# A change to a kernel

A Trainium2 kernel in raw Bass. Each change is traced through the code before it is run; then its result is given, and at the end why.

## The inputs

From the reference program:

~~~python
D_MODEL = 1024
BATCH = 1
SEQ = 512
DEPTH = 2
ROPE_THETA = 500000.0
NORM_EPS = 1e-6
Q_BLOCK = 128
MLA_HEADS = 8
MLA_NOPE_DIM = 64
MLA_ROPE_DIM = 32
MLA_QK_DIM = MLA_NOPE_DIM + MLA_ROPE_DIM
MLA_V_DIM = 64
MLA_Q_RANK = 384
MLA_KV_RANK = 256
CONV_CH = 512
CONV_WIDTH = 31
NSA_HEADS = 8
NSA_KV_GROUPS = 2
NSA_HEAD_DIM = 64
NSA_ROPE_DIM = NSA_HEAD_DIM // 4
NSA_N_BRANCH = 3
CMP_BLOCK = 32
CMP_STRIDE = 16
CMP_HIDDEN = 128
SLC_BLOCK = 64
SLC_TOP_N = 16
WINDOW = 512
NSA_Q_BLOCK = 64
FORCED_BLOCK_SCORE = 1e6
N_MIXERS = 3
D_FF = 4 * D_MODEL
IN_SPLITS = (
    MLA_Q_RANK,
    MLA_KV_RANK,
    MLA_ROPE_DIM,
    2 * CONV_CH,
    NSA_HEADS * NSA_HEAD_DIM,
    2 * NSA_N_BRANCH * NSA_KV_GROUPS * NSA_HEAD_DIM,
    NSA_N_BRANCH * NSA_HEADS,
    N_MIXERS * D_MODEL,
)
D_IN = sum(IN_SPLITS)
SPLIT_IDX = tuple(int(v) for v in np.cumsum(IN_SPLITS)[:-1])
CHUNK = 64
HEAD_DIM = 64
H_SPARSE = 8
H_FOX = 8
H_IDX = 8
D_IDX = 64
TOPK_MAX = 256
D_FF_2 = 2816
def setup_inputs(seed=0):
    out = dict(first_inputs(seed))
    for name, value in second_inputs(seed + 1).items():
        if name != "x":
            out[name + "_2"] = value
    return out
def setup_inputs(seed=0):
    import zlib
    import numpy as np
    out = dict(_drawn_inputs(seed))
    spreads = {}
    factors = {'g_mix': 6.67,
     'g_cq': 8.0,
     'g_ckv': 8.0,
     'g_q_mla': 8.0,
     'g_k_mla': 8.0,
     'b_glu': 8.0,
     'b_dw': 8.0,
     'g_conv_ln': 7.523,
     'b_conv_ln': 8.0,
     'b_conv_out': 8.0,
     'pe_cmp_k': 8.0,
     'pe_cmp_v': 4.383,
     'g_q_nsa': 8.0,
     'g_k_nsa': 8.0,
     'g_ffn': 3.004,
     'mod_b_2': 3.553,
     'norm1_g_2': 5.742,
     'norm2_g_2': 4.446,
     'conv_b_2': 8.0,
     'final_g_2': 2.706}
    for name, (base, spread) in spreads.items():
        noise = np.random.default_rng([zlib.crc32(name.encode()), seed]).standard_normal(out[name].shape)
        drawn = base * np.exp(spread * noise) if base else spread * noise
        out[name] = jnp.asarray(drawn.astype(out[name].dtype))
    for name, factor in factors.items():
        out[name] = (out[name] * factor).astype(out[name].dtype)
    return out
~~~

## The kernel

This version passes the check below. Parts that the changes do not touch are left out, as marked.

~~~python
from collections import namedtuple
from contextlib import ExitStack, contextmanager, nullcontext
import numpy as np
import concourse.bass as bass
from concourse import mybir
F32 = mybir.dt.float32
F32R = mybir.dt.float32r
BF16 = mybir.dt.bfloat16
I32 = mybir.dt.int32
ALU = mybir.AluOpType
ACT = mybir.ActivationFunctionType
AX = mybir.AxisListType.X
P = 128
T = 512
TT = T // P
D = 1024
KD = D // P
DEPTH = 2
EPS = 1e-6
NEG = -1e30
NH, DH = 8, 64
# ... lines 22 to 30 left out
RING = 4
CHUNK = 8 * P
# ... lines 33 to 80 left out
    for n, after in zip(numbers, numbers[1:] + [None]):
# ... lines 82 to 85 left out
    for ctx, _ in m.used:
# ... lines 87 to 96 left out
            def _(pool):
                clear_used(pool, m)
# ... lines 99 to 105 left out
def stage(m, names):
    with nullcontext() if m.chain else chain(m):
        block, live = m.chain
        ctx = ExitStack()
        m.named += 1
        sems = [ctx.enter_context(m.nc.semaphore(f"{s}_{m.parity}_{m.named}")) for s in names.split()]
        live.append((ctx, sems))
        yield block, sems
def recycle(m, passed, keep):
    block, live = m.chain
# ... lines 116 to 119 left out
    def _(pool):
        pool.wait_ge(*passed)
        clear_all(pool, sems)
        pool.sem_inc(m.recycled, 1)
    @block.sync
    def _(sp):
        sp.wait_ge(m.recycled, m.used_again)
    @block.scalar
    def _(act):
        act.wait_ge(m.recycled, m.used_again)
    @block.tensor
    def _(pe):
        pe.wait_ge(m.recycled, m.used_again)
    @block.vector
    def _(dve):
        dve.wait_ge(m.recycled, m.used_again)
    for ctx, _ in old:
# ... lines 137 to 146 left out
            def _(pool):
                clear_used(pool, m)
# ... lines 149 to 170 left out
def load_ahead_loop(sp, m, base, done, iters, body, beside=None):
    with loop(sp, iters) as i:
        for j in range(body):
# ... lines 174 to 176 left out
            sp.dma_start(slab(m, base + j), m.wstream[m.layer * m.per_layer + i * body + (m.stream_base + base + j + RING)])\
                .then_inc(m.landed[(base + j) % RING], 16)
def weights_hi(act, m, base, i, j, body, chunk_done, hi_ready, at=None, after=None):
# ... lines 180 to 190 left out
    m.nc.scalar.activation(m.w_hi[:, j % 2, :], slab(m, base + at), ACT.Copy).then_inc(hi_ready, 1)
def high_ahead(act, m, base, count, chunk_done=None, split=None):
    wait_chunk(act, m, base + count)
    if chunk_done:
        split = count if split is None else split
        act.wait_ge(chunk_done, split + split % 2)
    m.nc.scalar.activation(m.w_hi[:, 0, :], slab(m, base + count), ACT.Copy).then_inc(m.high_ready_ahead, 1)
    m.highs += 1
    m.high_made, m.high_by = chunk_flat(m, base + count), (m.high_ready_ahead, m.highs)
def low_ahead(pool, m, base, count, made):
    pool.wait_ge(m.high_ready_ahead, m.highs + 1)
    m.nc.gpsimd.tensor_tensor(m.w_lo[:, 0, :], slab(m, base + count), m.w_hi[:, 0, :].bitcast(F32), ALU.subtract).then_inc(made, 1)
    m.low_made, m.low_by = chunk_flat(m, base + count), (made, 1)
def weights_lo(pool, m, base, i, j, body, hi_ready, lo_ready, at=None):
# ... lines 205 to 210 left out
    m.nc.gpsimd.tensor_tensor(m.w_lo[:, j % 2, :], slab(m, base + (j if at is None else at)), m.w_hi[:, j % 2, :].bitcast(F32), ALU.subtract)\
# ... lines 212 to 218 left out
        for j in range(body):
            weights_lo(pool, m, base, i, j, body, hi_ready, lo_ready)
def split_hi(m, k, tile):
    return m.nc.scalar.activation(m.a_hi[:, k, :], tile, ACT.Copy)
# ... lines 223 to 229 stand in the diff
            m.nc.scalar.activation(m.a_hi[:, k, :], source(k), ACT.Identity, bias=make[1](k)).then_inc(src_hi, 1)
        else:
# ... lines 232 to 241 stand in the diff
        else:
            split_lo(m, k, source(k)).then_inc(src_lo, 1)
def unit_tile(w, u):
    return w[:, u * P:(u + 1) * P]
def keep_busy(m, bank, count):
    for _ in range(count):
        m.nc.tensor.matmul(m.ps[:, bank, 0:2 * P], m.con("ident", P), m.con("ident", 2 * P), start=True, stop=True)
def split_pass(pe, m, base, i, j, body, bank, hi_ready, lo_ready, p, fresh=None):
    w_hi, w_lo = m.w_hi[:, j % 2, :], m.w_lo[:, j % 2, :]
    hi_hi, hi_lo, lo_hi = (w_hi, m.a_hi, hi_ready), (w_hi, m.a_lo, None), (w_lo, m.a_hi, lo_ready)
# ... lines 252 to 257 left out
        mm = m.nc.tensor.matmul(bank, unit_tile(w, k), a[:, k, :], start=(p == 0 and k == 0), stop=(p == 2 and k == KD - 1))
    return mm
def first_products(pe, m, banks, hi_ready, lo_ready, src_hi, src_lo, chunk_done, after=After(), middle=None, lag=0):
    a_hi, a_lo = m.a_hi, m.a_lo
# ... lines 262 to 266 left out
    if lag:
# ... lines 268 to 276 left out
        for n in range(KD + lag):
            if n < KD:
                pe.wait_ge(src_lo, n + 1)
# ... lines 280 to 290 left out
        product(0, m.w_hi, a_hi, k, start=(n == 0))
# ... lines 292 to 296 left out
        product(1, m.w_hi, a_hi, k, start=(n == 0))
# ... lines 298 to 301 left out
        mm = product(0, m.w_hi, a_lo, k, stop=(n == KD - 1))
# ... lines 303 to 307 left out
        mm = product(1, m.w_lo, a_hi, k, stop=(n == KD - 1))
    mm.then_inc(chunk_done, 1)
def last_products(pe, m, j, count, bank, hi_ready, lo_ready, released, chunk_done):
    w_hi, w_lo = m.w_hi[:, j % 2, :], m.w_lo[:, j % 2, :]
# ... lines 312 to 317 left out
def split_products(pe, m, base, i, j, body, bank, hi_ready, lo_ready, fresh=None):
    for p in range(3):
        mm = split_pass(pe, m, base, i, j, body, bank, hi_ready, lo_ready, p, fresh)
# ... lines 321 to 331 left out
def turn_bank(m, dve, out, bank, mask, sems, n, scale=1.0):
# ... lines 333 to 341 left out
class Beside:
    NAMES = "fill_done fill_hi fill_lo fill_out"
# ... lines 344 to 346 left out
        self.done, self.hi_ready, self.lo_ready, self.out = sems
# ... lines 348 to 424 left out
def linear_stage(m, base, body, evac, source, extra="", sync_side=None, beside=None, tail=None, beside_act=None, after=After(), leave=False):
    assert body % RING == 0
    nc = m.nc
    with stage(m, "chunk_done hi_ready lo_ready src_hi src_lo evaced squared added released " + extra) as (block, (
            chunk_done, hi_ready, lo_ready, src_hi, src_lo, evaced, squared, added, released, *side)):
        sq = m.p.rearrange("p (k t) -> p k t", t=T)
        order = after.order or range(KD)
        last = body - 1
        @block.sync
        def _(sp):
            take(sp, after.slots_read)
            load_ahead_loop(sp, m, base, lo_ready, 1, body, beside=sync_side and (lambda i, j: sync_side(sp, i, j, *side)))
        @block.gpsimd
        def _(pool):
            weights_lo_loop(pool, m, base, hi_ready, lo_ready, 1, body)
            weights_lo(pool, m, base, 1, 0, body, hi_ready, lo_ready, body)
            m.low_made, m.low_by = chunk_flat(m, base + body), (lo_ready, body + 1)
        @block.tensor
        def _(pe):
            pe.sem_inc(chunk_done, 1)
            first_products(pe, m, (m.ps[:, 0, :], m.ps[:, 1, :]), hi_ready, lo_ready, src_hi, src_lo, chunk_done, after, after.pe_tail)
            for g in range(2, last if leave else body):
                if after.freed:
                    take(pe, after.freed(g))
                split_products(pe, m, base, 0, g, body, m.ps[:, g, :], hi_ready, lo_ready).then_inc(chunk_done, 1)
            if leave:
                if after.freed:
                    take(pe, after.freed(last))
                last_products(pe, m, last, body, m.ps[:, last, :], hi_ready, lo_ready, released, chunk_done)
                return
            pe.wait_ge(evaced, 2)
            tail[0](pe, *side)
        def square(act, g):
            act.wait_ge(evaced, g + 1)
            nc.scalar.activation(sq[:, g, :], m.x[:, g, :], ACT.Square).then_inc(squared, 1)
        @block.scalar
        def _(act):
# ... lines 462 to 467 left out
            for g in range(body):
                weights_hi(act, m, base, 0, g + 1, body, chunk_done, hi_ready, after=after)
                if beside_act:
                    beside_act(act, g, *side)
                if g == 0:
# ... lines 473 to 480 stand in the diff
            dve.wait_ge(squared, k + 1)
            if k > 1:
                dve.wait_ge(added, k - 1)
            nc.vector.tensor_tensor(sq[:, 0, :], sq[:, 0, :], sq[:, k, :], ALU.add).then_inc(added, 1)
        def evacuate(dve, g):
            dve.wait_ge(chunk_done, g + 2)
            evac(m.ps[:, g, :], g).then_inc(evaced, 1)
            if beside:
                beside(dve, g, *side)
        def low(dve, n):
            dve.wait_ge(src_hi, n + 1)
            split_lo(m, order[n], source(order[n])).then_inc(src_lo, 1)
        @block.vector
        def _(dve):
            for n in range(2):
                low(dve, n)
            if after.dve_tail:
                after.dve_tail(dve)
            for n in range(2, KD):
                low(dve, n)
            if after.dve_end:
                after.dve_end(dve)
            take(dve, after.all_ready)
            for g in range(last):
                evacuate(dve, g)
                if g > 1:
                    add_square(dve, g - 1)
            if leave:
                return
            evacuate(dve, last)
            tail[1](dve, *side)
# ... lines 512 to 522 left out
def down_stage(m, base, blocks, update, run=None, after=After()):
# ... lines 524 to 528 left out
    sq = m.p.rearrange("p (k t) -> p k t", t=T)
    hidden = lambda k: m.hidden[:, k, :]
    with stage(m, "chunk_done hi_ready lo_ready src_hi src_lo mod_added updated squared added finished "
# ... lines 532 to 555 left out
        def _(pool):
            weights_lo_loop(pool, m, base, hi_ready, lo_ready, turns, 4)
            for j in range(2 * rest):
                weights_lo(pool, m, base, turns, j, 4, hi_ready, lo_ready)
            low_ahead(pool, m, base, 2 * blocks, low_made)
# ... lines 561 to 588 left out
        def _(pe):
            pe.sem_inc(chunk_done, 1)
            products(pe, 0, 0, True, False)
            products(pe, 0, 1, False, False)
            with pe.Fori(1, turns - (1 - rest)) as i:
                for h in range(2):
                    products(pe, i, h, False, False)
            if rest:
                products(pe, turns, 0, False, True)
            else:
                products(pe, turns - 1, 0, False, False)
                products(pe, turns - 1, 1, False, True)
        @block.scalar
        def _(act):
# ... lines 603 to 626 left out
                block_(i, 0, True)
                block_(i, 1, True)
            if rest:
                block_(turns, 0, False)
# ... lines 631 to 642 stand in the diff
                for k in range(2):
                    dve.wait_ge(src_hi, i * 4 + 2 * h + k + 1)
                    split_lo(m, 2 * h + k, hidden(i * 4 + 2 * h + k)).then_inc(src_lo, 1)
            def add_square(k):
                dve.wait_ge(squared, k + 1)
                if k > 1:
                    dve.wait_ge(added, k - 1)
                nc.vector.tensor_tensor(sq[:, 0, :], sq[:, 0, :], sq[:, k, :], ALU.add).then_inc(added, 1)
# ... lines 651 to 681 left out
                    add_square(n - 1)
        return After(finished=(chunk_done, 2 * blocks + 1), ready=lambda k: (squared, k + 1), total=(added, KD - 3),
                     updated=lambda k: (updated, k + 1))
def refined_rsqrt(m, dve, step, done, v, root, out, tmp):
# ... lines 686 to 698 stand in the diff
        pe.wait_ge(*ready)
        for t in range(TT):
            mm = m.nc.tensor.matmul(m.ps[:, bank, t:t + 1], tile[:, t * P:(t + 1) * P], m.ones[:, 0:1],
                                    start=(n == 0 and t == 0), stop=(n == last and t == TT - 1))
    return mm
# ... lines 704 to 736 stand in the diff
            for c in range(2, RING):
# ... lines 738 to 770 stand in the diff
def cast_masks(m, dve):
    dve.wait_ge(m.loaded, 48)
    m.nc.vector.tensor_copy(m.ident_bf, m.ident).then_inc(m.cast, 1)
    m.nc.vector.tensor_copy(m.causal_bf, m.pt[:, T:T + P]).then_inc(m.cast, 1)
# ... lines 775 to 784 stand in the diff
                sp.wait_ge(*after.updated(0))
                sp.dma_start(m.par[:, 0:NPAR], params[m.layer]).then_inc(params_loaded, 16)
            for k in range(KD if dst else 0):
                sp.wait_ge(made, k + 1)
                sp.dma_start(m.outT.rearrange("(k p) t -> p k t", p=P)[:, k, :], dst(k)).then_inc(m.stored, 16)
            if dst:
                sp.wait_ge(m.stored, 16 * KD)
        @block.scalar
        def _(act):
            act.wait_ge(summed, 1)
            roots(m, act, root, var, rooted)
        @block.tensor
        def _(pe):
            pe.wait_ge(*after.updated(2))
            if modulate:
                over_partitions(m, (m.mod_accs[:, 0, :], m.mod_accs[:, 1, :]), 1).then_inc(mod_summed, 1)
            else:
                keep_busy(m, 2, 2)
# ... lines 803 to 809 stand in the diff
                dve.wait_ge(params_loaded, 16)
            if modulate:
                dve.wait_ge(mod_summed, 1)
                add_modulation_bias(m, 0, 2, m.ps[:, 1, 0:2 * KD]).then_inc(mod_biased, 1)
                dve.wait_ge(mod_biased, 1)
# ... lines 815 to 822 stand in the diff
            for k in range(KD if dst else 0):
# ... lines 824 to 830 stand in the diff
PT_BANKS = ((3, ((0, 0),)), (4, ((1, 0), (3, 384))), (5, ((2, 0),)))
PT_AT = {0: 0, 1: 512, 3: 896, 2: 1024}
PT_SPAN = {3: (0, 512), 4: (512, 512), 5: (1024, 256)}
def in_turn(pool, cut, made):
    made.then_inc(cut[0], 1)
# ... lines 836 to 847 left out
def attention_stage(m, nb, terms, values, masks, causal, out, totals, column, gates=(), base=0, taps=None, late=None, heads=NH, leave=False):
    nc = m.nc
    NU = heads * nb
    prob, pt, low, side = m.prob, m.pt_hi, m.pt_lo, m.o_side
    mx = m.small[:, 0:8]
    with stage(m, "masked scores maxed exped transposed hi_out lo_out pv_done side_out o_out multiplied tapped cut " + Beside.NAMES) as (block, (
# ... lines 854 to 858 left out
        def _(sp):
            for u in range(NU):
                if u % 3 == 1:
                    fill.load(sp, u // 3)
# ... lines 863 to 992 left out
        def _(pool):
            nc.gpsimd.memset(causal[:, 0:T - P], 0.0).then_inc(masked, 1)
            nc.gpsimd.tensor_copy(causal[:, T - P:T], m.causal_bf).then_inc(masked, 1)
            done = 0
            for n in range(2 * len(gates)):
                fill.low(pool, n)
                if n == 1 and late:
                    pool.wait_ge(fill.lo_ready, n + 1)
                    late[2](pool, cut)
                if taps and n >= 2:
                    upto = TAPS_LATE * (n - 1) // (2 * len(gates) - 2)
                    pool_taps(m, pool, multiplied, tapped, taps, taps + done, taps + upto)
                    done = upto
        return After(finished=(fill.done, len(gates) + 1), all_ready=(fill.out, len(gates)), total=(tapped, TAPS_LATE) if taps else None,
                     freed=lambda n: (o_out, NU) if n == 6 else (fill.out, len(gates)) if n == 7 else None, slots_read=(pv_done, NU))
def merge_stage(m, base, branches, after, parked=False, modulate=False):
    nc = m.nc
    NB = len(branches)
    with stage(m, "chunk_done hi_ready lo_ready src_hi src_lo gated added unparked mod_added mod_summed mod_biased first_done "
# ... lines 1012 to 1015 left out
        def _(sp):
            take(sp, after.slots_read)
            for j in range(4 * NB):
                for n in later[j + (j > 0):j + 2]:
                    load_modulation(m, sp, n, REST_MERGE[0], mod_added)
                load_ahead(sp, m, base + j, lo_ready, j + 1)
                if parked and j == 9:
                    sp.wait_ge(src_lo, 4 * NB)
                    sp.dma_start(m.x, m.parked).then_inc(unparked, 16)
        @block.gpsimd
        def _(pool):
            weights_lo_loop(pool, m, base, hi_ready, lo_ready, NB, 4)
            low_ahead(pool, m, base, 4 * NB, low_made)
# ... lines 1029 to 1102 left out
        def last(dve, n, done, count):
# ... lines 1104 to 1185 left out
def head_norm_stage(m, gates):
    nc = m.nc
    COLS, ROOTS = 8 + 8 + 12 + 1 + 8, 29
    table = (m.pt[:, at:at + TT * COLS] for at in (0, 160, 320))
    by_token = lambda a, w: a.rearrange("p (t c) -> p t c", c=w)
    var, rstd, tmp = (by_token(a, COLS) for a in table)
# ... lines 1192 to 1209 left out
        def _(sp):
            for j in range(len(gates)):
                fill.load(sp, j)
        @block.gpsimd
        def _(pool):
            for n in range(2 * len(gates)):
                fill.low(pool, n)
# ... lines 1217 to 1305 left out
def split_terms(m, slot):
    w_hi, w_lo = m.w_hi[:, slot, :], m.w_lo[:, slot, :]
# ... lines 1308 to 1320 left out
def first_front_stage(m, source, make, after):
# ... lines 1322 to 1329 left out
    bank = lambda n: m.ps[:, BANK[n % 3], :]
# ... lines 1331 to 1338 left out
    with stage(m, "chunk_done hi_ready lo_ready made src_hi src_lo slab_done parked sig_done halved keys_shifted values_shifted cleared "
# ... lines 1340 to 1349 left out
        def _(sp):
            if after.updated:
                sp.wait_ge(*after.updated(KD - 1))
            sp.dma_start(m.parked, m.x).then_inc(parked, 16)
            slabs = 0
            for c, chunk in enumerate(FIRST_FRONT):
                if chunk in number:
                    load_ahead(sp, m, base + c, lo_ready, number[chunk] + 1)
                else:
                    slabs += 1
                    load_ahead(sp, m, base + c, slab_done, slabs)
            sp.wait_ge(parked, 16)
# ... lines 1362 to 1382 left out
        def _(pe):
# ... lines 1384 to 1482 left out
            def unit(u):
# ... lines 1484 to 1486 left out
                w_hi, w_lo = m.w_hi[:, n % 2, :], m.w_lo[:, n % 2, :]
# ... lines 1488 to 1621 left out
        def _(dve):
# ... lines 1623 to 1637 left out
            def rotary_key(n):
                rows = slice(64, 96)
                b, key = bank(n)[rows, :], m.krope[rows, :]
                gain = m.param("gk_rope", 1)[rows]
# ... lines 1642 to 1650 left out
            def turn(n, k):
                dve.wait_ge(squared, k + 1)
                gain = m.param("gq_nsa" if k < 4 else "gk_nsa", 1)
# ... lines 1654 to 1803 left out
        def _(sp):
            for j in range(len(gates)):
                fill.load(sp, j)
# ... lines 1807 to 1920 left out
class Shares:
    NAMES = "cleared weighed packed turned rows_out picked spread_done normed"
    COLS, LOW = P, 64
    def __init__(self, m, totals, units, targets, sems):
        self.m, self.totals, self.units, self.targets, self.count = m, totals, units, targets, len(targets)
        self.cleared, self.weighed, self.packed, self.turned, self.rows_out, self.picked, self.spread_done, self.normed = sems
        self.banks = m.ps[:, 5, :], m.ps[:, 6, :]
        self.table, self.rows, self.picks = m.share_table, m.r(m.share_rows), m.r(m.share_picks)[:, 0:P * len(targets)]
    def pack(self, dve, gates=None):
# ... lines 1930 to 1933 left out
        done = 1
        if gates is not None:
# ... lines 1936 to 1939 left out
            done = 3
# ... lines 1941 to 1973 left out
def gate_stage(m, base, rest, logits, totals, units, targets, after, modulate=False, conv=False):
# ... lines 1975 to 1981 left out
    sq = m.conv_scratch[:, 0:4 * T].rearrange("p (k t) -> p k t", t=T)
    mu, var, rstd, tmp = (m.conv_scratch[:, k * T:(k + 1) * T] for k in range(4, 8))
    with stage(m, "chunk_done hi_ready lo_ready evaced mod_added totalled summed mean centred squared varied varsum rooted step rstd_done "
# ... lines 1985 to 1990 left out
        def _(sp):
            if modulate:
                take(sp, after.slots_read)
            for c in range(count):
                for n in later[c:c + 1]:
                    load_modulation(m, sp, n, 0, mod_added)
                load_ahead(sp, m, base + c, lo_ready, c + 1)
# ... lines 1998 to 2047 left out
        def _(pool):
            for c in range(count):
                weights_lo(pool, m, base, 0, c, count, hi_ready, lo_ready)
                if conv and 5 <= c < 9:
                    pair = c - 5
                    o = m.o_nsa[:, pair, :]
                    for b in range(2):
                        pool.wait_ge(shares.normed, 2 * pair + b + 1)
                        if b:
                            pool.wait_ge(merged, 2 * pair + 1)
                        nc.gpsimd.tensor_tensor(o, o, targets[2 * pair + b], ALU.add).then_inc(merged, 1)
            if count % 2 == 0:
                low_ahead(pool, m, base, count, low_made)
# ... lines 2061 to 2086 left out
        def evacuate(act, c):
            act.wait_ge(chunk_done, c + 2)
            nc.scalar.activation(rest[c], m.ps[:, c % BANKS, :], ACT.Sigmoid).then_inc(evaced, 1)
        @block.scalar
        def _(act):
            weights_hi(act, m, base, 0, 0, count, chunk_done, hi_ready)
            for c in range(count):
# ... lines 2094 to 2099 left out
                if conv and c == 1:
                    act.wait_ge(summed, 1)
# ... lines 2102 to 2104 left out
                if conv and c == 2:
                    for k in range(CCH):
                        act.wait_ge(centred, k + 1)
                        nc.scalar.activation(sq[:, k, :], x(k), ACT.Square).then_inc(squared, 1)
                if conv and c == 4:
                    act.wait_ge(varsum, 1)
                    nc.scalar.activation(rstd, m.ps[:, 7, :], ACT.Sqrt, bias=m.eps, scale=1.0 / CONV_CH).then_inc(rooted, 1)
                    nc.scalar.activation(var, m.ps[:, 7, :], ACT.Identity, bias=m.eps, scale=1.0 / CONV_CH).then_inc(rooted, 1)
                if conv and c == 8:
                    for k in range(CCH):
                        act.wait_ge(scaled, k + 1)
                        nc.scalar.activation(sq[:, k, :], x(k), ACT.Sigmoid, bias=m.param("b_ln", 4)[:, k:k + 1]).then_inc(sig_done, 1)
# ... lines 2117 to 2122 left out
        def bank_freed(n):
            if n < BANKS:
                return evaced, n + BANKS * ((count - 1 - n) // BANKS) + 1
            return (shares.normed, len(targets)) if n < 7 else (rooted, 2) if conv else None
        first = len(targets) - 4 if conv else 0
        return After(finished=(chunk_done, count + 1), released=lambda k: (released, k + 1) if k < KD - 1 else (chunk_done, count + 1),
                     ready=lambda k: (shares.normed, first + k + 1), freed=bank_freed, all_ready=(evaced, count), logits_ready=(logits_done, len(logits)),
                     branch_ready=(merged, 8) if conv else (shares.normed, len(targets)), total=(conv_done, CCH) if conv else None,
                     slots_read=(mod_added, KD) if modulate else None, act_tail=lambda act: evacuate(act, count - 1))
def squared_up_stage(m, base, iters, gain, after):
# ... lines 2133 to 2143 stand in the diff
            load_ahead_loop(sp, m, base, lo_ready, iters, BODY)
        @block.gpsimd
        def _(pool):
            weights_lo_loop(pool, m, base, hi_ready, lo_ready, iters, BODY)
            weights_lo(pool, m, base, iters, 0, BODY, hi_ready, lo_ready, COUNT)
            m.low_made, m.low_by = chunk_flat(m, base + COUNT), (lo_ready, COUNT + 1)
        @block.tensor
        def _(pe):
            def chunk(i, g):
                split_products(pe, m, base, i, g, BODY, m.ps[:, g, :], hi_ready, lo_ready).then_inc(chunk_done, 1)
            def sums(pe):
                take(pe, after.freed(SUMS_BANK))
                take(pe, after.total)
                for t in range(TT):
                    mm = nc.tensor.matmul(m.ps[:, SUMS_BANK, t:t + 1], sq[:, t * P:(t + 1) * P], m.ones[:, 0:1], start=True, stop=True)
# ... lines 2159 to 2168 stand in the diff
                for g in range(BODY):
                    pe.wait_ge(evaced, i * BODY + g - BODY + 1)
                    chunk(i, g)
            for g in range(BODY - 1):
                pe.wait_ge(evaced, (iters - 2) * BODY + g + 1)
                chunk(iters - 1, g)
            pe.wait_ge(evaced, COUNT - BODY)
            last_products(pe, m, BODY - 1, COUNT, m.ps[:, BODY - 1, :], hi_ready, lo_ready, released, chunk_done)
        def square(act, i, g):
            act.wait_ge(evaced, i * BODY + g + 1)
            out = m.hidden[:, i * BODY + g, :]
            nc.scalar.activation(out, out, ACT.Square).then_inc(squared, 1)
        @block.scalar
        def _(act):
            def high(k):
                act.wait_ge(*after.released(k))
                act.wait_ge(*after.ready(k))
                nc.scalar.activation(m.a_hi[:, k, :], m.x[:, k, :], ACT.Copy, scale=gain(k)).then_inc(src_hi, 1)
# ... lines 2187 to 2192 left out
            act.wait_ge(summed, 1)
            nc.scalar.activation(root, m.ps[:, SUMS_BANK, 0:TT], ACT.Sqrt, bias=m.eps, scale=1.0 / D).then_inc(rooted, 1)
            nc.scalar.activation(var, m.ps[:, SUMS_BANK, 0:TT], ACT.Identity, bias=m.eps, scale=1.0 / D).then_inc(rooted, 1)
            weights_hi(act, m, base, 0, 2, BODY, chunk_done, hi_ready)
            act.wait_ge(spread_done, 1)
            nc.scalar.activation(rstd, m.ps[:, SPREAD, :], ACT.Copy).then_inc(spread_out, 1)
# ... lines 2199 to 2212 left out
        def _(dve):
            def low(k):
                dve.wait_ge(src_hi, k + 1)
                nc.vector.scalar_tensor_tensor(m.a_lo[:, k, :], m.x[:, k, :], gain(k), m.a_hi[:, k, :].bitcast(F32), ALU.mult, ALU.subtract)\
                    .then_inc(src_lo, 1)
            for k in range(KD - 3):
                low(k)
            after.dve_tail(dve)
            for k in range(KD - 3, KD - 1):
                low(k)
            after.dve_end(dve)
# ... lines 2224 to 2232 stand in the diff
                    dve.wait_ge(chunk_done, i * BODY + g + 2)
                    nc.vector.scalar_tensor_tensor(m.hidden[:, i * BODY + g, :], m.ps[:, g, :], 0.0, rstd, ALU.max, ALU.mult).then_inc(evaced, 1)
        return After(finished=(chunk_done, COUNT + 1), released=lambda k: (released, k + 1) if k < KD - 1 else (chunk_done, COUNT + 1),
                     ready=lambda k: (squared, k + 1), freed=lambda n: (evaced, COUNT - BODY + n + 1) if n < BODY else None,
                     all_ready=(squared, COUNT), act_tail=lambda act: square(act, iters - 1, BODY - 1))
# ... lines 2238 to 2244 left out
def first_layer(m, follow):
# ... lines 2246 to 2253 left out
    after = lambda tile: lambda j, qt: tile[:, T - P * (qt + 1):T]
# ... lines 2255 to 2258 left out
    add_x = lambda bank, n: nc.vector.tensor_tensor(m.x[:, n, :], m.x[:, n, :], bank, ALU.add)
    with chain(m):
# ... lines 2261 to 2271 left out
        if m.layer < DEPTH - 1:
            added = linear_stage(m, C1["wout"], 8, add_x, scratch, after=merged, leave=True)
        else:
            positions = Positions(m)
            added = linear_stage(m, C1["wout"], 8, add_x, scratch, extra=Positions.NAMES, after=merged, leave=True,
# ... lines 2277 to 2281 left out
        done = down_stage(m, C1["ff_down"], FF1 // P // 2, add_x, 0 if m.layer == DEPTH - 1 else None, up)
        follow(done)
class Positions:
    NAMES = "pos_loaded step args lut"
    def __init__(self, m):
        self.m, self.done = m, 0
# ... lines 2288 to 2384 left out
def front_stage(m, source, make, gates, after):
# ... lines 2386 to 2395 left out
    bank = lambda c: m.ps[:, BANKS[c % 3], :]
    score_bank = lambda n, w: m.ps[:, SCORES[n % 3], 0:w]
    on_act = [1] + list(range(10, 18)) + list(range(22, count))
    turned_as = {c: n for n, c in enumerate([0] + list(range(2, 10)))}
    ones = m.p[0:NH, 2 * T:3 * T]
# ... lines 2401 to 2403 left out
    with stage(m, "chunk_done hi_ready lo_ready made src_hi src_lo evaced cos_done shuffled sin_done tile_turned keys_out rows_turned "
# ... lines 2405 to 2410 left out
        def _(sp):
            for c in range(count):
                load_ahead(sp, m, base + c, lo_ready, c + 1)
                if c == LAST + 1:
                    sp.wait_ge(scored, len(order))
                    sp.wait_ge(cum_done, 2)
                    sp.wait_ge(filled, 1)
                    for h in range(NH):
                        sp.dma_start(m.qf[64:65, h, :], cum[h:h + 1, 0, :]).then_inc(rows_set, 16)
                        sp.dma_start(m.qf[65:66, h, :], ones[h:h + 1, :]).then_inc(rows_set, 16)
                        sp.dma_start(m.kf[64:65, h, :], ones[h:h + 1, :]).then_inc(rows_set, 16)
                        sp.dma_start(m.kf[65:66, h, :], cum[h:h + 1, 1, :]).then_inc(rows_set, 16)
            sp.wait_ge(rows_set, 16 * 4 * NH)
# ... lines 2424 to 2511 left out
        def _(act):
# ... lines 2513 to 2516 left out
            for c in range(count):
# ... lines 2518 to 2549 left out
                if 10 <= c < 18:
                    n, dst = c - 10, m.qf if c < 14 else m.kf
# ... lines 2552 to 2626 left out
        def _(sp):
            def turn(i, modulate):
                if modulate:
                    sp.wait_ge(mod_added, i)
                    sp.dma_start(m.up_slot, m.modw[i + (m.layer * REST + REST_UP[0] - 1)]).then_inc(m.mod_landed[2], 16)
                for j in range(4):
                    sp.wait_ge(lo_ready, i * 4 + j + 1)
                    sp.dma_start(slab(m, base + j), m.wstream[i * 4 + (m.layer * m.per_layer + m.stream_base + base + j + RING)])\
                        .then_inc(m.landed[(base + j) % RING], 16)
            turn(0, False)
            with sp.Fori(1, MOD_END) as i:
                turn(i, True)
            with sp.Fori(MOD_END, 11) as i:
                turn(i, False)
        @block.gpsimd
        def _(pool):
            weights_lo_loop(pool, m, base, hi_ready, lo_ready, 11, 4)
            weights_lo(pool, m, base, 11, 0, 4, hi_ready, lo_ready, 44)
            m.low_made, m.low_by = chunk_flat(m, base + 44), (lo_ready, 45)
# ... lines 2646 to 2764 left out
def second_front(m, par, after):
    scratch = lambda k: m.p[:, k * T:(k + 1) * T]
    shift, gain = (lambda k: m.mod[:, k:k + 1]), (lambda k: m.gains[:, k:k + 1])
    begun = joined_norm_stage(m, after, modulate=True, params=par)
    front_stage(m, scratch, normed_tiles(m, scratch, gain, shift), second_gates(m)[0:FRONT_GATES], begun)
def second_layer(m, follow):
# ... lines 2771 to 2775 left out
    gain = lambda a: lambda k: m.gains[:, 8 * a + k:8 * a + k + 1]
# ... lines 2777 to 2794 left out
    with chain(m):
# ... lines 2796 to 2804 left out
        added = linear_stage(m, C2["wout"], 8, gated_add(2), scratch, extra="mod_added mod_summed mod_ended", after=merged,
# ... lines 2806 to 2810 left out
        done = down_stage(m, C2["ff_down"], NF2 // 2, gated_add(5), m.layer + 1 if m.layer + 1 < DEPTH else None, up)
# ... lines 2812 to 2830 left out
def build(nc, wstream, modw_first, modw, par1, par2, con, causal, tri, vecs, pos, xT, outT):
    with ExitStack() as ctx:
        start = -(-nc.sbuf_base // 32) * 32
        arena = ctx.enter_context(nc.sbuf_tensor("arena", [P, NARENA], F32))
        split = {at: nc.alloc_sbuf_tensor_at(f"split{at}", [P, count * T], F32R, offset=start + 4 * (AR["work"] + at * T))
                 for at, count in SPLIT_TILES}
        w_hi, w_lo = (ctx.enter_context(nc.sbuf_tensor(n_, [P, 2, CHUNK], F32R)) for n_ in ("weights_hi", "weights_lo"))
        a_hi, a_lo = (ctx.enter_context(nc.sbuf_tensor(n_, [P, KD, T], F32R)) for n_ in ("moving_hi", "moving_lo"))
        ps = ctx.enter_context(nc.psum_tensor("ps", [P, 8, T], F32))
        landed = [ctx.enter_context(nc.semaphore(f"weights_landed{s}")) for s in range(RING)]
# ... lines 2841 to 2843 left out
        x_loaded = [ctx.enter_context(nc.semaphore(f"stream_loaded{n}")) for n in range(4)]
# ... lines 2845 to 2855 left out
        m.nc, m.wstream, m.landed, m.passed = nc, wstream, landed, passed
# ... lines 2857 to 2863 left out
        m.loaded, m.x_loaded, m.cast, m.outT, m.stored = loaded, x_loaded, cast, outT, stored
# ... lines 2865 to 2873 left out
        m.ps = ps[:, :, :]
        m.ring = tiles("ring", 0, RING, CHUNK)
        m.x = tiles("x", 0, KD)
        m.hidden = tiles("work", 13 * T, 36)
        m.w_hi, m.w_lo, m.a_hi, m.a_lo = w_hi[:, :, :], w_lo[:, :, :], a_hi[:, :, :], a_lo[:, :, :]
        m.p, m.pt = work(50, 8 * T), work(58, 1280)
# ... lines 2880 to 2890 left out
        m.rstd_tile = work(61)
# ... lines 2892 to 2895 left out
        m.ident, m.ones, m.bd64 = m.con("ident", P), m.con("ones", P), m.con("bd64", P)
# ... lines 2897 to 2902 left out
        m.rstd = ps[:, 7, :]
# ... lines 2904 to 2947 left out
            def _(sp):
                for s in range(RING):
                    sp.wait_ge(landed[s], 16 * (NCHUNKS // RING + 1))
# ... lines 2951 to 3145 left out
~~~

## The check

Each version is built for the chip and then run in the instruction-level simulator with its race detector on. The run must end, and the outputs must be finite and agree with the reference within bounds. A version can fail by a data race, a semaphore race, a deadlock, NaN or inf, wrong values, a read of memory that it has not written, or a refusal by the build. The simulator fills memory that was never written with NaN and refuses most reads of bytes that still belong to an earlier tile.

## Change 1, to the kernel above

~~~diff
--- before.py
+++ after.py
@@ -223,7 +223,7 @@
 def split_lo(m, k, tile):
     return m.nc.vector.tensor_tensor(m.a_lo[:, k, :], tile, m.a_hi[:, k, :].bitcast(F32), ALU.subtract)
 def split_source_hi(act, m, source, make, made, src_hi):
-    for k in range(KD):
+    for k in range(1 if make and not make[1] else 0, KD):
         if make:
             act.wait_ge(made, k + 1)
         if make and make[1]:
@@ -232,10 +232,14 @@
             split_hi(m, k, source(k)).then_inc(src_hi, 1)
 def split_source_lo(dve, m, source, make, made, src_hi, src_lo):
     if make:
+        if not make[1]:
+            make[0](0, m.a_hi[:, 0, :]).then_inc(src_hi, 1)
         for k in range(KD):
             make[0](k).then_inc(made, 1)
     for k in range(KD):
         dve.wait_ge(src_hi, k + 1)
+        if make and k == 0:
+            dve.wait_ge(made, 1)
         if make and make[1]:
             m.nc.vector.scalar_tensor_tensor(m.a_lo[:, k, :], source(k), make[1](k), m.a_hi[:, k, :].bitcast(F32), ALU.add, ALU.subtract)\
                 .then_inc(src_lo, 1)
@@ -473,8 +477,9 @@
                     act.wait_ge(src_lo, KD)
                 if g < last:
                     square(act, g)
+                if g == 4 and not leave:
+                    m.nc.scalar.preload_act_table_set("sqrt_and_others")
             if not leave:
-                m.nc.scalar.preload_act_table_set("sqrt_and_others")
                 square(act, last)
             m.high_made, m.high_by = chunk_flat(m, base + body), (hi_ready, body + 1)
         def add_square(dve, k):
@@ -631,12 +636,12 @@
             else:
                 block_(turns - 1, 0, True)
                 block_(turns - 1, 1, False)
+            m.nc.scalar.preload_act_table_set("sqrt_and_others")
             for k in range(KD):
                 act.wait_ge(updated, k + 1)
                 nc.scalar.activation(sq[:, k, :], m.x[:, k, :], ACT.Square).then_inc(squared, 1)
                 if k == 2:
                     high_ahead(act, m, base, 2 * blocks, chunk_done)
-                    m.nc.scalar.preload_act_table_set("sqrt_and_others")
         @block.vector
         def _(dve):
             def cut(i, h):
@@ -686,13 +691,11 @@
     nc = m.nc
     nc.vector.reciprocal(out, root).then_inc(step, 1)
     dve.wait_ge(step, done + 1)
-    nc.vector.tensor_tensor(tmp, v, out, ALU.mult).then_inc(step, 1)
+    nc.vector.scalar_tensor_tensor(tmp, out, -0.5, out, ALU.mult, ALU.mult).then_inc(step, 1)
     dve.wait_ge(step, done + 2)
-    nc.vector.tensor_tensor(tmp, tmp, out, ALU.mult).then_inc(step, 1)
+    nc.vector.tensor_tensor(tmp, tmp, v, ALU.mult).then_inc(step, 1)
     dve.wait_ge(step, done + 3)
-    nc.vector.tensor_scalar(tmp, tmp, -0.5, 1.5, ALU.mult, ALU.add).then_inc(step, 1)
-    dve.wait_ge(step, done + 4)
-    return nc.vector.tensor_tensor(out, out, tmp, ALU.mult)
+    return nc.vector.scalar_tensor_tensor(out, tmp, 1.5, out, ALU.add, ALU.mult)
 def root_sums(m, pe, groups, bank):
     last = len(groups) - 1
     for n, (ready, tile) in enumerate(groups):
@@ -704,33 +707,28 @@
 def roots(m, act, root, var, rooted):
     m.nc.scalar.activation(root, m.ps[:, 0, 0:TT], ACT.Sqrt, bias=m.eps, scale=1.0 / D).then_inc(rooted, 1)
     m.nc.scalar.activation(var, m.ps[:, 0, 0:TT], ACT.Identity, bias=m.eps, scale=1.0 / D).then_inc(rooted, 1)
-def spread_roots(m, pe, diag, diag_done, spread_done):
+def spread_roots(m, pe, root, inverted, spread_done, bank=7):
+    pe.wait_ge(inverted, 1)
     for t in range(TT):
-        pe.wait_ge(diag_done, t + 1)
-        mm = m.nc.tensor.matmul(m.ps[:, 7, t * P:(t + 1) * P], m.ones, diag[:, t * P:(t + 1) * P], start=True, stop=True)
+        mm = m.nc.tensor.matmul(m.ps[:, bank, t * P:(t + 1) * P], root[:, t:t + 1].to_broadcast([P, P]), m.ident, start=True, stop=True)
     mm.then_inc(spread_done, 1)
-def diagonals(m, dve, root, diag, diag_done):
-    for t in range(TT):
-        m.nc.vector.tensor_scalar(diag[:, t * P:(t + 1) * P], m.ident, root[:, t:t + 1], None, ALU.mult).then_inc(diag_done, 1)
+WARMING = 36
 def opening_norm_stage(m, params, xT, con, vecs, causal):
     nc = m.nc
     sq = m.p.rearrange("p (k t) -> p k t", t=T)
-    diag = m.pt[:, 0:T]
     var, root, tmp = m.small[:, 0:TT], m.small[:, 4:4 + TT], m.small[:, 8:8 + TT]
     FIRST = 2 * P + 1
-    on_dve = (1, 4, 7)
-    on_act = [k for k in range(KD) if k not in on_dve]
-    with stage(m, "ident_loaded params_loaded squared dve_squared summed rooted step inverted diag_done spread_done") as (block, (
-            ident_loaded, params_loaded, squared, dve_squared, summed, rooted, step, inverted, diag_done, spread_done)):
+    with stage(m, "ident_loaded params_loaded squared last_squared added summed rooted step inverted spread_done warmed high_ready") as (block, (
+            ident_loaded, params_loaded, squared, last_squared, added, summed, rooted, step, inverted, spread_done, warmed, high_ready)):
         @block.sync
         def _(sp):
             x = xT.rearrange("(k p) t -> p k t", p=P)
             for n in range(4):
                 sp.dma_start(m.x[:, 2 * n:2 * n + 2, :], x[:, 2 * n:2 * n + 2, :]).then_inc(m.x_loaded[n], 16)
             sp.dma_start(m.con("ident", FIRST), con[:, 0:FIRST]).then_inc(ident_loaded, 16)
+            sp.dma_start(m.ring[:, 0, :], m.wstream[0]).then_inc(m.landed[0], 16)
             sp.dma_start(m.par[:, 0:NPAR], params[m.layer]).then_inc(params_loaded, 16)
-            for c in range(2):
-                sp.dma_start(m.ring[:, c, :], m.wstream[c]).then_inc(m.landed[c], 16)
+            sp.dma_start(m.ring[:, 1, :], m.wstream[1]).then_inc(m.landed[1], 16)
             sp.dma_start(m.con("bd64", NCON - 2 * KD - FIRST), con[:, FIRST:NCON - 2 * KD]).then_inc(m.loaded, 16)
             sp.dma_start(m.con("final_g", 2 * KD), vecs).then_inc(m.loaded, 16)
             sp.dma_start(m.pt[:, T:T + P], causal).then_inc(m.loaded, 16)
@@ -738,33 +736,47 @@
                 sp.dma_start(m.ring[:, c, :], m.wstream[c]).then_inc(m.landed[c], 16)
             for n in range(4):
                 sp.wait_ge(m.x_loaded[n], 16)
+        @block.gpsimd
+        def _(pool):
+            pool.wait_ge(added, KD - 2)
+            low_ahead(pool, m, 0, 0, warmed)
         @block.scalar
         def _(act):
             m.nc.scalar.preload_act_table_set("sqrt_and_others")
-            for k in on_act:
+            for k in range(KD - 1):
                 act.wait_ge(m.x_loaded[k // 2], 16)
                 nc.scalar.activation(sq[:, k, :], m.x[:, k, :], ACT.Square).then_inc(squared, 1)
+            high_ahead(act, m, 0, 0)
             act.wait_ge(ident_loaded, 16)
             act.wait_ge(summed, 1)
             roots(m, act, root, var, rooted)
         @block.tensor
         def _(pe):
+            pe.wait_ge(high_ready, 1)
+            for _ in range(WARMING):
+                nc.tensor.matmul(m.ps[:, 2, :], m.w_hi[:, 1, 0:P], m.w_hi[:, 1, 0:T], start=True, stop=True)
             pe.wait_ge(ident_loaded, 16)
-            groups = [((dve_squared, on_dve.index(k) + 1) if k in on_dve else (squared, on_act.index(k) + 1), sq[:, k, :]) for k in range(KD)]
-            root_sums(m, pe, groups, 0).then_inc(summed, 1)
+            root_sums(m, pe, (((added, KD - 1), sq[:, 0, :]),), 0).then_inc(summed, 1)
             keep_busy(m, 2, 3)
-            spread_roots(m, pe, diag, diag_done, spread_done)
+            spread_roots(m, pe, root, inverted, spread_done)
             pe.wait_ge(m.loaded, 48)
         @block.vector
         def _(dve):
-            for k in on_dve:
-                dve.wait_ge(m.x_loaded[k // 2], 16)
-                nc.vector.tensor_tensor(sq[:, k, :], m.x[:, k, :], m.x[:, k, :], ALU.mult).then_inc(dve_squared, 1)
+            nc.vector.memset(m.w_hi[:, 1, 0:T].bitcast(F32), 1.0).then_inc(high_ready, 1)
+            last = KD - 1
+            for k in range(1, KD):
+                if k == last:
+                    dve.wait_ge(m.x_loaded[k // 2], 16)
+                    nc.vector.tensor_tensor(sq[:, k, :], m.x[:, k, :], m.x[:, k, :], ALU.mult).then_inc(last_squared, 1)
+                    dve.wait_ge(last_squared, 1)
+                else:
+                    dve.wait_ge(squared, k + 1)
+                if k > 1:
+                    dve.wait_ge(added, k - 1)
+                nc.vector.tensor_tensor(sq[:, 0, :], sq[:, 0, :], sq[:, k, :], ALU.add).then_inc(added, 1)
             dve.wait_ge(ident_loaded, 16)
             dve.wait_ge(rooted, 2)
             refined_rsqrt(m, dve, step, 0, var, root, root, tmp).then_inc(inverted, 1)
-            dve.wait_ge(inverted, 1)
-            diagonals(m, dve, root, diag, diag_done)
             dve.wait_ge(params_loaded, 16)
             dve.wait_ge(spread_done, 1)
         return After(ready=lambda k: (params_loaded, 16))
@@ -775,10 +787,9 @@
 def joined_norm_stage(m, after, modulate=False, params=None, dst=None, gain=None):
     nc = m.nc
     sq = m.p.rearrange("p (k t) -> p k t", t=T)
-    diag = m.pt[:, 0:T]
     var, root, tmp = m.small[:, 0:TT], m.small[:, 4:4 + TT], m.small[:, 8:8 + TT]
-    with stage(m, "summed rooted step inverted diag_done spread_done mod_summed mod_biased gained params_loaded made") as (block, (
-            summed, rooted, step, inverted, diag_done, spread_done, mod_summed, mod_biased, gained, params_loaded, made)):
+    with stage(m, "summed rooted step inverted spread_done mod_summed mod_biased gained params_loaded made") as (block, (
+            summed, rooted, step, inverted, spread_done, mod_summed, mod_biased, gained, params_loaded, made)):
         @block.sync
         def _(sp):
             if params is not None:
@@ -803,7 +814,7 @@
             groups = ((after.total, sq[:, 0, :]), (after.ready(KD - 2), sq[:, KD - 2, :]), (after.ready(KD - 1), sq[:, KD - 1, :]))
             root_sums(m, pe, groups, 0).then_inc(summed, 1)
             keep_busy(m, 2, 3)
-            spread_roots(m, pe, diag, diag_done, spread_done)
+            spread_roots(m, pe, root, inverted, spread_done)
         @block.vector
         def _(dve):
             if params is not None:
@@ -815,8 +826,6 @@
                 modulated_gain(m, 0, 1, "g1").then_inc(gained, 1)
             dve.wait_ge(rooted, 2)
             refined_rsqrt(m, dve, step, 0, var, root, root, tmp).then_inc(inverted, 1)
-            dve.wait_ge(inverted, 1)
-            diagonals(m, dve, root, diag, diag_done)
             if modulate:
                 dve.wait_ge(gained, 1)
             dve.wait_ge(spread_done, 1)
@@ -824,7 +833,7 @@
                 nc.vector.scalar_tensor_tensor(dst(k), m.x[:, k, :], gain(k), m.rstd, ALU.mult, ALU.mult).then_inc(made, 1)
         return after._replace(ready=lambda k: (params_loaded, 16))
 def normed_tiles(m, dst, gain, shift=None):
-    return lambda k: m.nc.vector.scalar_tensor_tensor(dst(k), m.x[:, k, :], gain(k), m.rstd, ALU.mult, ALU.mult), shift
+    return lambda k, out=None: m.nc.vector.scalar_tensor_tensor(dst(k) if out is None else out, m.x[:, k, :], gain(k), m.rstd, ALU.mult, ALU.mult), shift
 SCORE_BANKS = ((0, ((3, 0),)), (1, ((0, 0), (2, 128))), (2, ((1, 0),)))
 HUGE = 3e38
 PROB_AT = {0: 0, 1: 128, 2: 384, 3: 768}
@@ -2133,11 +2142,11 @@
     nc = m.nc
     BODY, SUMS_BANK, SPREAD = 4, 5, 7
     COUNT = iters * BODY
-    sq, diag, rstd = m.p[:, 0:T], m.pt[:, 0:T], m.rstd_tile
+    sq, rstd = m.p[:, 0:T], m.rstd_tile
     var, root, tmp = m.small[:, 0:TT], m.small[:, 4:4 + TT], m.small[:, 8:8 + TT]
-    with stage(m, "chunk_done hi_ready lo_ready src_hi src_lo evaced squared summed rooted step inverted diag_done spread_done "
+    with stage(m, "chunk_done hi_ready lo_ready src_hi src_lo evaced squared summed rooted step inverted spread_done "
                   "spread_out released") as (block, (
-            chunk_done, hi_ready, lo_ready, src_hi, src_lo, evaced, squared, summed, rooted, step, inverted, diag_done, spread_done,
+            chunk_done, hi_ready, lo_ready, src_hi, src_lo, evaced, squared, summed, rooted, step, inverted, spread_done,
             spread_out, released)):
         @block.sync
         def _(sp):
@@ -2159,10 +2168,7 @@
                 mm.then_inc(summed, 1)
             pe.sem_inc(chunk_done, 1)
             first_products(pe, m, (m.ps[:, 0, :], m.ps[:, 1, :]), hi_ready, lo_ready, src_hi, src_lo, chunk_done, after, sums)
-            for t in range(TT):
-                pe.wait_ge(diag_done, t + 1)
-                mm = nc.tensor.matmul(m.ps[:, SPREAD, t * P:(t + 1) * P], m.ones, diag[:, t * P:(t + 1) * P], start=True, stop=True)
-            mm.then_inc(spread_done, 1)
+            spread_roots(m, pe, root, inverted, spread_done, SPREAD)
             for g in range(2, BODY):
                 chunk(0, g)
             with pe.Fori(1, iters - 1) as i:
@@ -2224,9 +2230,6 @@
             low(KD - 1)
             dve.wait_ge(rooted, 2)
             refined_rsqrt(m, dve, step, 0, var, root, root, tmp).then_inc(inverted, 1)
-            dve.wait_ge(inverted, 1)
-            for t in range(TT):
-                nc.vector.tensor_scalar(diag[:, t * P:(t + 1) * P], m.ident, root[:, t:t + 1], None, ALU.mult).then_inc(diag_done, 1)
             dve.wait_ge(spread_out, 1)
             with loop(dve, iters) as i:
                 for g in range(BODY):
~~~

### Trace

1. Hunks in order.
 - `split_source_hi`: ACT skips k=0 when `make` has no shift. Touches `a_hi[:,0]`, `src_hi`.
 - `split_source_lo`: DVE writes `a_hi[:,0]` itself and increments `src_hi`; new `made` wait at k=0.
 - `linear_stage`: table preload moved to g==4 when `not leave`.
 - `down_stage`: table preload moved ahead of the squares.
 - `refined_rsqrt`: three `step` increments instead of four; new operation order.
 - `spread_roots`: broadcast `root` column as stationary, `ident` as moving; waits `inverted`. `diagonals` removed.
 - Opening stage: ring DMA order, ACT/DVE squares, running sum in `sq[:,0]`, warming matmuls on bank 2 from `w_hi` slot 1, early `high_ahead`/`low_ahead` for chunk 0.
 - `joined_norm_stage`, `squared_up_stage`: `diag` and `diag_done` gone.
 - `normed_tiles`: optional `out`.

2. `split_source_*`. Without a shift, DVE issues `make[0](0, m.a_hi[:, 0, :]).then_inc(src_hi, 1)`, then the eight `made` increments. ACT starts at k=1 with `act.wait_ge(made, 2)` and increments `src_hi` seven times. The total is 8, as before. Can ACT's increment be the one that meets `src_hi >= 1`? ACT passes only after the second `made`, which is the third DVE instruction. The Trainium skill calls the VectorE queue strict FIFO, with the next op starting only after the pipe empties, so the DVE increment of `src_hi` is earlier. A wait for k+1 is therefore met by DVE's one and ACT's tiles 1..k. The count names the right tile.

3. The low part of k=0: `dve.wait_ge(src_hi, 1)`, then `dve.wait_ge(made, 1)`, then `a_lo[:,0] = source(0) - a_hi[:,0]`. Both inputs are written and waited for. At k=1, `src_hi >= 2` comes from ACT, which had waited for `made >= 2`. In the shifted case ACT still does all eight and `make[0](0, ...)` with two arguments is not called. The lambda's new `out=None` accepts the second argument, and `dst(k) if out is None` keeps the old form.

4. Who last read `a_hi[:,0]`? At the start, nobody. After `down_stage`, PE's products are followed on PE by `root_sums` and `spread_roots`, and DVE has waited `spread_done`. The Trainium skill says matmuls complete in program order, so the old reads are over. Gain and `m.rstd`: DVE waited `params_loaded` and `spread_done` in the norm stage. Closed.

5. Preloads. After g==4 in `linear_stage`, the printed ACT work is Copy and Square. In `down_stage` what follows is Square and the Copy of `high_ahead`. The Trainium skill says cheap functions are filler in every set and that the back end puts in a load where one is needed. `beside_act` bodies are not printed; a preload alters no data in any case.

6. `refined_rsqrt` with y = 1/root: tmp = -0.5·y·y, tmp = tmp·v, out = (tmp + 1.5)·y. That is y(1.5 - 0.5·v·y²), as before. Waits are done+1, done+2, done+3 for reciprocal and two products; each is matched. Would an alias of `tmp` and `v` break it, since `tmp` is now written before `v` is read? The printed sets are `m.small[:, 0:TT]` against `8:8+TT`, and in `head_norm_stage` separate slices of a table. Distinct. Does a caller count four steps? The printed callers pass done = 0 and use `inverted`. The call in `head_norm_stage` is left out, so a count there cannot be read.

7. `spread_roots`. out[m,n] = sum over k of root[k,t]·ident[k,n] = root[n,t] for every m. The old ones-by-diagonal product gave root[n,t] too. Operands: stationary [128,128] with column step 0, moving [128,128], both from the fp32 arena; output 128 columns of bank 7 at t·128. The fp32 route has no FWL, and the step is inside its range anyway. `pe.wait_ge(inverted, 1)` orders the read after the final in-place write of `root`. Is `root` overwritten while PE reads? In both norm stages DVE ends on `spread_done`; in `squared_up_stage` it waits `spread_out`, which ACT raises after `spread_done`. Closed.

8. Removed waits. Every `diag_done` wait and increment goes together; names and unpacked tuples match: opening has 11 names and 11 targets, joined 9 and 9, squared-up 15 and 15. `ident` is read by PE: opening waits `ident_loaded`, and later stages follow it on PE.

9. Opening sums. ACT squares k=0..6, `squared` reaching 7. DVE at k=1 waits `squared >= 2`, `added` becomes 1; k=2 waits 3 and `added >= 1`; k=6 waits 7 and `added >= 5`; k=7 waits `x_loaded[3]`, squares, waits `last_squared`, waits `added >= 6`, and makes `added` 7. PE waits `(added, KD - 1)` = 7 and reads `sq[:,0]`. `root_sums` with one group: start at t=0 only, columns 1..3 find cleared bits and overwrite, stop at t=3. The sum is complete.

10. Warming. DVE memsets `w_hi[:,1,0:512]` to 1.0 and increments `high_ready`; PE waits 1 and runs 36 matmuls of 512 columns into bank 2, one full bank, each start=True. No other engine uses bank 2 here. The next writer of `w_hi` slot 1 is ACT for chunk 1; ACT has waited `summed`, which PE raises after the warming. Is the operand legal? Slot 1 is declared F32R and the memset goes through `.bitcast(F32)`; 1.0 is exact in any rounding. A builder rule that fp32r operands must come from an fp32r-typed write would refuse it. The Trainium skill does not say whether one exists, so this stays a risk, not a finding.

11. Chunk 0 ahead. SP loads ring 0 once, ring 1 once, rings 2 and 3 in the loop; no slot is loaded twice. `high_ahead(act, m, 0, 0)` has `chunk_done` None, writes `w_hi[:,0]`, and raises `high_ready_ahead`; `wait_chunk`'s body is left out. Pool is traced first, so `m.highs + 1` = 1, then ACT makes `m.highs` 1: the same order as in `down_stage`. Pool waits `added >= 6`, then the high part, reads slab 0 (landed before ACT's copy), writes `w_lo[:,0]` and raises `warmed`.

12. Does the next stage honour the ready chunk? `high_made` and `low_made` are `chunk_flat(m, 0)`. The branches in `weights_hi` and `weights_lo` are left out, but `down_stage` hands over through the same two helpers with a semaphore of its own stage. Does `warmed` live long enough? The opening stage's `params_loaded` is also returned in `After(ready=...)` for later use, so its semaphores are meant to outlive the stage. PE reads slot 0 only in the next stage; Pool's write has no earlier reader.

13. Weighing. Every printed count, alias and ordering closes. The riskiest new access is the DVE write of `a_hi[:,0]` sharing `src_hi` with ACT, closed by `act.wait_ge(made, k + 1)` starting at k=1. The remaining doubts are the F32-viewed memset feeding an fp32r matmul (a refusal) and unseen callers counting `step`. The forecast is a pass.

Verdict before the run: it passes the check (chance of passing: 72 in 100).

### Result

The version passed the check.

## Why change 1 passed

A near version failed with a data race:

~~~text
RaceCondition: Single-core race (core 0)
READ(arena) without proper synchronization with prior op WRITE(arena) which is DVE instruction #15, but this READ is only synchronized with DVE instructions through #14.
Prior Instruction I-1625 : DVE TensorScalarPtr out=[dt.float32@arena_set+33792:[[44587, 128], [1, 512]]] in=[dt.float32@arena_set+4096:[[44587, 128], [1, 512]], dt.float32@arena_set+40448:[[44587, 128], [1, 1]], dt.float32@ps_set+3584:[[4096, 128], [1, 512]]] op0=AluOpType.mult reverse0=False op1=AluOpType.mult reverse1=False apply_transpose=False is_tensor_scalar_addr=False is_scalar_tensor_tensor=True is_tensor_tensor_scan=False negate_second_output=False  update:S[made_1_2]++1
[cut]
~~~

From that version to this one:

~~~diff
--- before.py
+++ after.py
@@ -239,4 +239,6 @@
     for k in range(KD):
         dve.wait_ge(src_hi, k + 1)
+        if make and k == 0:
+            dve.wait_ge(made, 1)
         if make and make[1]:
             m.nc.vector.scalar_tensor_tensor(m.a_lo[:, k, :], source(k), make[1](k), m.a_hi[:, k, :].bitcast(F32), ALU.add, ALU.subtract)\
~~~

The weakest place is tile 0 of a source without a shift. In the old kernel ACT waited `made >= 1` before making `a_hi[:,0]`, so DVE's `src_hi >= 1` also covered its own write of `source(0)`. Now DVE raises `src_hi` itself with `make[0](0, m.a_hi[:, 0, :])`, one instruction before it writes `source(0)`. The subtraction into `a_lo[:,0]` reads both. The added `dve.wait_ge(made, 1)` covers the second write.

The near version lacks exactly that wait. Its message names DVE #15, a write of the arena that updates `made_1_2`, and a READ synchronized only through #14. So #15 is the first `make[0](k)`, and #14 is likely the `a_hi[:,0]` write with its `src_hi` increment. The reader is cut off; it is likely the k=0 `split_lo`.

For k >= 1, ACT still waits `made >= k + 1` before its `src_hi` increment, so the old chain holds. The deciding rule, that DVE program order does not cover a same-engine read after write, comes from the message. The Trainium skill agrees, but measured one intervening DVE op as enough to remove the stale read, and seven stand between here. The effect on a chip is not run.

The trace in hindsight. The forecast was right. Step 3 decided it: both inputs of the k=0 subtraction are waited for. Step 13 ranks the shared `src_hi` as riskiest, where the near version's fault is the read of `source(0)`.

Step 8 is false: "opening has 11 names and 11 targets, joined 9 and 9, squared-up 15 and 15". They are 12, 10 and 14, on both sides.

Step 2 is false in "the next op starting only after the pipe empties": a next op that is not held starts earlier, and the DRAIN is no visibility fence.

The pass settles for the checker the doubts on the F32 memset feeding an fp32r matmul and on callers counting `step`. Steps 5, 6, 10, 11 and 12 rested partly on left-out lines.

To carry over. When an engine takes over a semaphore increment that another engine used to make, list every write the old wait covered through that engine's own waits, including the waiting engine's own earlier writes, and find a wait for each.
